# A change to a kernel

A Trainium2 kernel in Tile. Each change is traced through the code before it is run; then its result is given, and at the end why.

## The inputs

From the reference program:

~~~python
D_MODEL = 1024
BATCH = 1
SEQ = 512
DEPTH = 2
N_MIXERS = 2
S5_GROUP = 16
S5_GROUPS = D_MODEL // S5_GROUP
S5_STATE = 64
N_HEADS = 16
HEAD_DIM = D_MODEL // N_HEADS
IDX_HEADS = 8
IDX_DIM = 64
TOPK_MAX = 256
Q_BLOCK = 128
ROPE_THETA = 10000.0
D_FF = ((8 * D_MODEL // 3 + 255) // 256) * 256
N_S5 = (DEPTH + 1) // 2
N_DSA = DEPTH // 2
DSA_PROJ = 3 * D_MODEL + IDX_HEADS * IDX_DIM + IDX_DIM + IDX_HEADS
EPS = 1e-6
kernel_name = 'hybrid_s5_dsa_swiglu_trunk'
_drawn_inputs = setup_inputs
def setup_inputs(seed: int = 0) -> dict:
    key = jax.random.key(seed)
    ks = jax.random.split(key, 20)
    f32 = jnp.float32
    nrm = lambda k, shape, s: jax.random.normal(k, shape, f32) * s
    x = jax.random.normal(ks[0], (BATCH, SEQ, D_MODEL), f32)
    n_idx = jnp.arange(S5_STATE, dtype=f32)
    s5_lambda_re = -0.5 + nrm(ks[1], (N_S5, S5_GROUPS, S5_STATE), 0.01)
    s5_lambda_im = math.pi * n_idx[None, None, :] + nrm(ks[2], (N_S5, S5_GROUPS, S5_STATE), 0.01)
    s5_log_dt = jax.random.uniform(ks[3], (N_S5, S5_GROUPS), f32, math.log(1e-3), math.log(1e-1))
    s5_b_re = nrm(ks[4], (N_S5, S5_GROUPS, S5_STATE, S5_GROUP), (2 * S5_GROUP) ** -0.5)
    s5_b_im = nrm(ks[5], (N_S5, S5_GROUPS, S5_STATE, S5_GROUP), (2 * S5_GROUP) ** -0.5)
    s5_c_re = nrm(ks[6], (N_S5, S5_GROUPS, S5_GROUP, S5_STATE), (2 * S5_STATE) ** -0.5)
    s5_c_im = nrm(ks[7], (N_S5, S5_GROUPS, S5_GROUP, S5_STATE), (2 * S5_STATE) ** -0.5)
    s5_d = nrm(ks[8], (N_S5, D_MODEL), 1.0)
    s5_w_glu = nrm(ks[9], (N_S5, D_MODEL, 2 * D_MODEL), D_MODEL ** -0.5)
    dsa_w_in = nrm(ks[10], (N_DSA, D_MODEL, DSA_PROJ), D_MODEL ** -0.5)
    dsa_q_norm = 1.0 + nrm(ks[11], (N_DSA, HEAD_DIM), 0.02)
    dsa_k_norm = 1.0 + nrm(ks[12], (N_DSA, HEAD_DIM), 0.02)
    dsa_w_o = nrm(ks[13], (N_DSA, D_MODEL, D_MODEL), D_MODEL ** -0.5)
    ffn_w_gate_up = nrm(ks[14], (DEPTH, D_MODEL, 2 * D_FF), D_MODEL ** -0.5)
    ffn_w_down = nrm(ks[15], (DEPTH, D_FF, D_MODEL), D_FF ** -0.5)
    norm_mix = 1.0 + nrm(ks[16], (DEPTH, D_MODEL), 0.02)
    norm_ffn = 1.0 + nrm(ks[17], (DEPTH, D_MODEL), 0.02)
    return {'x': x, 's5_lambda_re': s5_lambda_re, 's5_lambda_im': s5_lambda_im, 's5_log_dt': s5_log_dt,
            's5_b_re': s5_b_re, 's5_b_im': s5_b_im, 's5_c_re': s5_c_re, 's5_c_im': s5_c_im,
            's5_d': s5_d, 's5_w_glu': s5_w_glu, 'dsa_w_in': dsa_w_in, 'dsa_q_norm': dsa_q_norm,
            'dsa_k_norm': dsa_k_norm, 'dsa_w_o': dsa_w_o, 'ffn_w_gate_up': ffn_w_gate_up,
            'ffn_w_down': ffn_w_down, 'norm_mix': norm_mix, 'norm_ffn': norm_ffn}
def setup_inputs(seed=0):
    import zlib
    import numpy as np
    out = dict(_drawn_inputs(seed))
    spreads = {}
    factors = {'s5_lambda_re': 8.0, 'dsa_q_norm': 8.0, 'dsa_k_norm': 8.0, 'norm_mix': 2.902}
    for name, (base, spread) in spreads.items():
        noise = np.random.default_rng([zlib.crc32(name.encode()), seed]).standard_normal(out[name].shape)
        drawn = base * np.exp(spread * noise) if base else spread * noise
        out[name] = jnp.asarray(drawn.astype(out[name].dtype))
    for name, factor in factors.items():
        out[name] = (out[name] * factor).astype(out[name].dtype)
    return out
~~~

## The kernel

This version passes the check below. Parts that the changes do not touch are left out, as marked.

~~~python
from contextlib import ExitStack
from functools import partial
import numpy as np
import concourse.bass as bass
import concourse.tile as tile
from concourse import mybir
from concourse.masks import make_identity
from concourse._compat import with_exitstack
F32 = mybir.dt.float32
F32R = mybir.dt.float32r
BF16 = mybir.dt.bfloat16
I32 = mybir.dt.int32
# ... lines 13 to 15 left out
PSUM = bass.MemoryType.PSUM
P = 128
D = 1024
S = 512
KT = D // P
FF = 2816
FT = FF // P
EPS = 1e-6
TB = S // P
G = 64
H16 = 16
SP = 64
GP = G // 2
T8 = 8
# ... lines 30 to 36 stand in the diff
LN2_LO = -2.12194440e-4
EXPC = (1.9875691500e-4, 1.3981999507e-3, 8.3334519073e-3, 4.1665795894e-2, 1.6666665459e-1, 5.0000001201e-1)
TWO_PI = 0.6366197723675814
PIO2 = (1.5703125, 4.837512969970703125e-4, 7.549789948768648e-8)
SINC = (-1.9515295891e-4, 8.3321608736e-3, -1.6666654611e-1)
COSC = (2.443315711809948e-5, -1.388731625493765e-3, 4.166664568298827e-2)
NH = 16
HD = 64
IH = 8
TOPK = 128
FILL = -1.0e30
GONE = -3.0e38
NEG = 2.0**100
AHEAD = 2
NA = 15
NB = 4
def rope_consts():
    inv = (10000.0 ** (-np.arange(0, HD, 2) / HD)).astype(np.float32)
    ang = np.arange(S, dtype=np.float32)[:, None] * inv[None, :]
# ... lines 56 to 61 stand in the diff
    def new(self, dt=F32):
        self.n += 1
        return self.pool.tile(self.shape, dt, name=f"{self.tag}{self.n}")
    def tt(self, a, b, op, out=None):
        out = self.new() if out is None else out
        self.eng.tensor_tensor(out, a, b, op=op)
        return out
    def mul(self, a, b, out=None):
        return self.tt(a, b, ALU.mult, out)
    def add(self, a, b, out=None):
        return self.tt(a, b, ALU.add, out)
    def sub(self, a, b, out=None):
        return self.tt(a, b, ALU.subtract, out)
    def ts(self, a, s1, s2, op0, op1=None, out=None):
        out = self.new() if out is None else out
        if op1 is None:
            self.eng.tensor_scalar(out, a, s1, None, op0=op0)
        else:
            self.eng.tensor_scalar(out, a, s1, s2, op0=op0, op1=op1)
        return out
    def stt(self, a, s, b, op0, op1, out=None):
# ... lines 83 to 128 stand in the diff
        self.mul(ar, br, t1)
        self.mul(ai, bi, t2)
        self.mul(ar, bi, t3)
        self.mul(ai, br, t4)
        return self.sub(t1, t2, outr), self.add(t3, t4, outi)
class Trunk:
    def __init__(self, tc, ctx):
        self.tc, self.nc = tc, tc.nc
        nc = tc.nc
        self.cp = ctx.enter_context(tc.tile_pool(name="const", bufs=1))
        self.xp = ctx.enter_context(tc.tile_pool(name="xp", bufs=1))
        self.hp = ctx.enter_context(tc.tile_pool(name="hp", bufs=1))
        self.wp = ctx.enter_context(tc.tile_pool(name="wp", bufs=3))
        self.ap = ctx.enter_context(tc.tile_pool(name="ap", bufs=1))
        self.tp = ctx.enter_context(tc.tile_pool(name="tp", bufs=2))
        self.pp = ctx.enter_context(tc.tile_pool(name="pp", bufs=4, space=PSUM))
        self.ident = self.cp.tile([P, P], F32, name="ident")
        make_identity(nc, self.ident)
        self.ones = self.cp.tile([P, P], F32, name="ones")
        nc.vector.memset(self.ones, 1.0)
        self.mean = self.cp.tile([P, 1], F32, name="mean")
        nc.vector.memset(self.mean, 1.0 / D)
        self.mhalf = self.cp.tile([P, 8], F32, name="mhalf")
        nc.vector.memset(self.mhalf, -0.5)
        self.x = None
        self.turn = 0
    def slot(self, tag, shape, name, dt=F32):
        return self.ap.tile(shape, dt, name=name, tag=tag)
    def scratch(self, k, shape, name, dt=F32):
        return self.xp.tile(shape, dt, name=name, tag=f"x{k}")
    def hslot(self, k, shape, name, dt=F32):
        return self.hp.tile(shape, dt, name=name, tag=f"h{k}")
    def tmp(self, tag, name=None):
        bufs = dict(A=2, B=2, ssq=1)[tag]
        return self.tp.tile([P, S], F32, name=name or tag, tag=tag, bufs=bufs)
    def acc(self, which=None):
        if which is None:
            self.turn = 1 - self.turn
            which = self.turn
        return self.pp.tile([P, S], F32, name=f"acc{which}", bufs=2)
    def tr(self):
        return self.pp.tile([P, S], F32, name="tr", bufs=2)
    def lg(self):
        return self.pp.tile([P, S], F32, name="lg", bufs=2)
    def wblock(self, src, nk, cols, lo_engine=None):
        nc = self.nc
        raw_t = self.wp.tile([P, KT * P], F32, name="w_raw", bufs=2)
        hi_t = self.wp.tile([P, KT * P], F32R, name="w_hi", bufs=3)
        lo_t = self.wp.tile([P, KT * P], F32R, name="w_lo", bufs=3)
        raw, hi, lo = (t[:, : nk * cols] for t in (raw_t, hi_t, lo_t))
        v = "p (k c) -> p k c"
        nc.sync.dma_start(out=raw.rearrange(v, k=nk), in_=src)
        nc.scalar.activation(hi, raw, AF.Copy)
        if lo_engine is None:
            nc.vector.tensor_tensor(lo, raw, hi, op=ALU.subtract)
        else:
            lo_engine.tensor_tensor(lo, raw, hi, op=ALU.subtract)
        return hi.rearrange(v, k=nk), lo.rearrange(v, k=nk)
    def mm3(self, out, whi, wlo, xx, start, stop):
        mm = self.nc.tensor.matmul
        mm(out, lhsT=whi, rhs=xx[:, 0], start=start, stop=False)
        mm(out, lhsT=whi, rhs=xx[:, 1], start=False, stop=False)
        mm(out, lhsT=wlo, rhs=xx[:, 0], start=False, stop=stop)
    def norm_split(self, gain):
# ... lines 193 to 195 left out
        for k in range(KT):
# ... lines 197 to 202 left out
            else:
                sq = self.tmp("A", "sq")
# ... lines 205 to 215 left out
    def rinv_bcast(self, rt):
# ... lines 217 to 220 left out
        pb = self.tr()
        nc.tensor.matmul(pb, lhsT=self.ones, rhs=diag, start=True, stop=True)
# ... lines 223 to 225 left out
    def ffn(self, gain, w_gu, w_dn, after=None):
# ... lines 227 to 232 left out
        for f in range(NA):
            a.append(("a", f))
        for f in range(NA, FT):
            a.append(("b", (f - NA) // 2, (f - NA) % 2))
        at, big = [], {}
        for f in range(FT):
            ps = []
            for off in (0, FF):
                whi, wlo = self.wblock(gu[:, :, off + f * P : off + (f + 1) * P], KT, P)
                pt = self.acc()
                for k in range(KT):
                    self.mm3(pt, whi[:, k], wlo[:, k], h[k], k == 0, k == KT - 1)
                ps.append(pt)
            g = self.tmp("A", "g")
            nc.vector.tensor_tensor(g, ps[0], rinv, op=ALU.mult)
            nc.scalar.activation(g, g, AF.Silu)
            u = self.tmp("B", "u")
            nc.vector.tensor_tensor(u, ps[1], rinv, op=ALU.mult)
            nc.vector.tensor_tensor(u, u, g, op=ALU.mult)
            if a[f][0] == "a":
                t = self.slot(f"a{f}", [P, 2, S], f"f{f}", F32R)
            else:
                _, i, j = a[f]
                if i not in big:
                    big[i] = self.slot(f"b{i}", [P, 2, 2, S], f"fb{i}", F32R)
                t = big[i][:, j]
            nc.scalar.activation(t[:, 0], u, AF.Copy)
            nc.vector.tensor_tensor(t[:, 1], u, t[:, 0], op=ALU.subtract)
            at.append(t)
        for d in range(KT):
            pt = self.acc()
            f0 = 0
            for n in (8, 7, 7):
                whi, wlo = self.wblock(dn[:, f0 : f0 + n, d * P : (d + 1) * P], n, P)
                for j in range(n):
                    f = f0 + j
                    self.mm3(pt, whi[:, j], wlo[:, j], at[f], f == 0, f == FT - 1)
                f0 += n
            if after is not None and d > 0:
                after(d - 1)
            nc.vector.tensor_tensor(self.x[d], pt, self.x[d], op=ALU.add)
# ... lines 274 to 286 stand in the diff
        hB = self.hslot(4, [P, 2, GP, H16], "hB")
        hC = self.hslot(5, [P, 2, GP, H16], "hC")
        Br, Bd, Bs = hB[:, 0], hB[:, 1], hC[:, 0]
        pst = [hC[:, 1].rearrange("p g h -> p (g h)").rearrange("p (k g) -> p k g", k=T8),
               self.tmp("ssq", "psti").rearrange("p (k g) -> p k g", k=T8)]
        Cst = self.hslot(6, [P, G, H16], "Cst")
        Csw = sp.tile([P, G, H16], F32, name="Csw")
        Dd = self.hslot(7, [P, D], "Dd")
        pwr = sp.tile([P, 9, GP], F32, name="pwr")
        pwi = sp.tile([P, 9, GP], F32, name="pwi")
        qr = sp.tile([P, T8, GP], F32, name="qr")
        qi = sp.tile([P, T8, GP], F32, name="qi")
        qs = sp.tile([P, T8, GP], F32, name="qs")
        ephr = sp.tile([P, 6, GP], F32, name="ephr")
        ephi = sp.tile([P, 6, 2, GP], F32, name="ephi")
        r8 = sp.tile([P, GP], F32, name="r8")
        lam = sp.tile([GP, 2, P], F32, name="lam")
        nc.sync.dma_start(out=lam[:, 0], in_=lre.rearrange("(gp g2) p -> gp (g2 p)", g2=2))
# ... lines 305 to 446 stand in the diff
            def tb(t):
                return t[:, gs].unsqueeze(2).to_broadcast(sh4)
            W = self.slot(f"a{8 + u % 2}", [P, 2, UGP, T8, H16], "W")
            k1 = self.scratch(0, sh4, "k1")
            k2 = self.scratch(1, sh4, "k2")
            V.tensor_tensor(k1, tb(Br), pw(qs), op=ALU.mult)
            V.tensor_tensor(k2, tb(Bs), pw(qi), op=ALU.mult)
# ... lines 454 to 483 stand in the diff
                n = 1 << i
                sh = [P, 2, UGP, n]
                e1t = sp.tile([P, 2, UGP, NCH // 2], F32, name="e1")
                e2t = sp.tile([P, 2, UGP, NCH // 2], F32, name="e2")
                e1, e2 = e1t[:, :, :, :n], e2t[:, :, :, :n]
                mr = ephr[:, i, gs].unsqueeze(1).unsqueeze(3).to_broadcast(sh)
                mi = ephi[:, i, :, gs].unsqueeze(3).to_broadcast(sh)
# ... lines 491 to 510 stand in the diff
            Eb = E[:, 0:1].to_broadcast(sh)
# ... lines 512 to 523 stand in the diff
            V.tensor_tensor(z2, z[:, ::-1], ES[:, ::-1], op=ALU.mult)
            for i in range(2):
                for g2 in range(2):
                    hs = slice(g2 * SP, (g2 + 1) * SP)
# ... lines 528 to 537 stand in the diff
                def tb(t):
# ... lines 539 to 556 stand in the diff
            yk = self.slot(f"a{u}", [P, 2, S], f"y{u}", F32R)
            pv = pt.rearrange("p (i c) -> p i c", c=NCH)
            hi = yk[:, 0].rearrange("p (c i) -> p i c", i=T8)
            lo = yk[:, 1].rearrange("p (c i) -> p i c", i=T8)
            AC.activation(hi, pv, AF.Copy)
# ... lines 562 to 593 stand in the diff
            r = self.slot(f"a{8 + t}", [P, D], f"xr{t}")
            nc.sync.dma_start(out=r, in_=xt[:, t])
            xr.append(r)
        self.x = []
        for k in range(KT):
            xk = self.xp.tile([P, S], F32, name=f"xk{k}", tag=f"x{k}")
            px = self.tr()
            for t in range(TB):
                PE.transpose(px[:, t * P : (t + 1) * P], xr[t][:, k * P : (k + 1) * P], ident)
            AC.activation(xk, px, AF.Copy)
            self.x.append(xk)
        for d in range(KT):
            ps = []
            for i in (1, 0):
                ps.append(glu_sum(d, i, cut[d, i], KT))
            sg = self.tmp("A", "sg")
            vl = self.tmp("B", "vl")
            V.tensor_tensor(sg, ps[0], part[d // 2][:, d % 2, 1], op=ALU.add)
            AC.activation(sg, sg, AF.Sigmoid)
            V.tensor_tensor(vl, ps[1], part[d // 2][:, d % 2, 0], op=ALU.add)
            V.tensor_tensor(vl, vl, sg, op=ALU.mult)
            V.tensor_tensor(self.x[d], self.x[d], vl, op=ALU.add)
        st.close()
    def rope(self, out, src, tab, t, nh, a, b):
        nc = self.nc
        H = HD // 2
        cosb = tab[:, t, 0:HD].unsqueeze(1).to_broadcast([P, nh, HD])
        nc.vector.tensor_tensor(a, src, cosb, op=ALU.mult)
        half = "p n (s d) -> p n s d"
        sinb = tab[:, t, HD : 2 * HD].rearrange("p (s d) -> p s d", s=2).unsqueeze(1).to_broadcast([P, nh, 2, H])
        nc.vector.tensor_tensor(b.rearrange(half, s=2), src.rearrange(half, s=2)[:, :, ::-1], sinb, op=ALU.mult)
        nc.vector.tensor_tensor(out, a, b, op=ALU.add)
    def dsa(self, gain, w_in, qg, kg, w_o, rope_ap):
        nc, tc = self.nc, self.tc
        V, PL, AC, PE = nc.vector, nc.gpsimd, nc.scalar, nc.tensor
        win = w_in.rearrange("(k p) f -> p k f", p=P)
        wo = w_o.rearrange("(k p) d -> p k d", p=P)
        st = ExitStack()
        sp = st.enter_context(tc.tile_pool(name="dsas", bufs=1, side="right", reuse_waits="tile"))
        h, rt = self.norm_split(gain)
        rtab = self.slot("b3", [P, 3, TB, 2 * HD], "rtab")
        nc.sync.dma_start(out=rtab[:, 0], in_=rope_ap.rearrange("(t p) c -> p t c", p=P))
        H = HD // 2
        for i, g in ((1, qg), (2, kg)):
            gbt = sp.tile([P, HD], F32, name=f"rope_g{i}")
            nc.sync.dma_start(out=gbt, in_=g.rearrange("(o d) -> o d", o=1).to_broadcast([P, HD]))
# ... lines 640 to 647 left out
        PL.affine_select(out=masks[0], in_=masks[0], compare_op=ALU.is_ge, fill=-NEG, base=0,
                         pattern=[[-1, P]], channel_multiplier=1)
        r2 = sp.tile([P, TB], F32, name="r2")
        V.tensor_tensor(r2, rt, rt, op=ALU.mult)
# ... lines 652 to 659 left out
        qi = [[big[:, 2 * e : 2 * e + 2] for e in range(2)]
              for big in (self.slot(f"b{i}", [P, 4, S], f"qi{i}", F32R) for i in range(2))]
        ki = self.slot("a12", [P, 2, S], "ki", F32R)
        def weights(c0, n):
            nk = min(KT, KT * P // n)
            out = []
            for k0 in range(0, KT, nk):
                m = min(nk, KT - k0)
                whi, wlo = self.wblock(win[:, k0 : k0 + m, c0 : c0 + n], m, n, PL)
                out += [(whi[:, j], wlo[:, j]) for j in range(m)]
            return out
        def project(w, t, n):
            pt = self.acc(proj_bank[0])
            ts = slice(t * P, (t + 1) * P)
# ... lines 674 to 709 left out
        def put_q(dst, ro, t, odd=1):
# ... lines 711 to 808 left out
        def outputs(s):
            if s == 2:
                return [self.slot(t, [P, 2, S], f"o{t}", F32R) for t in ("a10", "a11")]
            ob = self.slot({0: "b0", 1: "b1", 3: "b3"}[s], [P, 2, 2, S], f"ob{s}", F32R)
            return [ob[:, 0], ob[:, 1]]
        steps = [(s, b, i) for s in range(4) for b in range(TB) for i in range(4)]
# ... lines 815 to 829 left out
            sm = sp.tile([P, 1], F32, name="sm", bufs=4)
# ... lines 831 to 899 left out
        with tc.manual_schedule(engines={mybir.EngineType.PE}):
# ... lines 901 to 916 left out
        pt = self.tr()
# ... lines 918 to 947 left out
def kernel(**inputs):
# ... lines 949 to 957 left out
    for name, a in named.items():
        arrays[f"in_{name}_dram"] = a
        args.append(nc.dram_tensor(f"in_{name}_dram", a.shape, _mybir.dt.from_np(a.dtype), kind="ExternalInput").ap())
    for i, (shape, dtype) in enumerate(_OUTS):
        dt = _mybir.dt.from_np(_np.dtype(dtype))
        args.append(nc.dram_tensor(f"out_{i}_dram", shape, dt, kind="ExternalOutput").ap())
# ... lines 964 to 967 left out
~~~

## The check

Each version is built for the chip and then run in the instruction-level simulator with its race detector on. The run must end, and the outputs must be finite and agree with the reference within bounds. A version can fail by a data race, a semaphore race, a deadlock, NaN or inf, wrong values, a read of memory that it has not written, or a refusal by the build. The simulator fills memory that was never written with NaN and refuses most reads of bytes that still belong to an earlier tile. Tile gives a tile its slot at its first write; tiles of one tag take their slots in the order in which the code first writes them, while other ready work may be reordered; a deadlock over slots is found when the kernel is built. The race detector takes semaphore waits and drains, with what follows from them, as order. Queue order serves between TensorE's matmuls and transposes, except in the row-tile case below; on another engine it does not order a compute instruction's write after an earlier compute instruction's read, whatever the distance. It also counts as data races, when nothing orders them, two engines on one PSUM bank and 32-partition quadrant, reads included; two matmuls from different row tiles of one tiling mode into one bank and quadrant; and two Pool instructions in which different Q7 cores both read or both write the same 16 partitions, the cores being counted from each operand's start partition. A wait on an engine's compute instruction covers its earlier compute instructions. Most reads of SBUF or PSUM bytes last written under another tensor's name are refused, padding included.

## Change 1, to the kernel above

~~~diff
--- before.py
+++ after.py
@@ -30,7 +30,10 @@
 NCH = S // T8
 UN = 8
 UGP = GP // UN
-GLU_BLOCKS = (0, 0, 4, 4, 2, 2, 2, 2)
+GLU_BLOCKS = (0, 3, 3, 3, 2, 2, 2, 1)
+PIECES = ((0, 0), (1, 0), (2, 2), (4, 2), (3, 2), (4, 3), (5, 3), (4, 3))
+VADD = False
+GLO = False
 ROUND = 12582912.0
 LOG2E = 1.4426950408889634
 LN2_HI = 0.693359375
@@ -56,6 +59,16 @@
     cos = np.cos(ang).astype(np.float32)
     sin = np.sin(ang).astype(np.float32)
     return np.concatenate([cos, cos, -sin, sin], axis=1)
+def braid(*steps):
+    out, live = [None] * len(steps), list(enumerate(steps))
+    while live:
+        for it in list(live):
+            try:
+                next(it[1])
+            except StopIteration as e:
+                out[it[0]] = e.value
+                live.remove(it)
+    return out
 class Small:
     def __init__(self, eng, pool, shape, tag):
         self.eng, self.pool, self.shape, self.tag, self.n = eng, pool, list(shape), tag, 0
@@ -83,46 +96,82 @@
         out = self.new() if out is None else out
         self.eng.scalar_tensor_tensor(out, a, s, b, op0=op0, op1=op1)
         return out
-    def exp(self, x, out=None):
+    def exp_steps(self, x):
         x = self.ts(x, -87.0, 88.0, ALU.max, ALU.min)
+        yield
         n = self.ts(x, LOG2E, ROUND, ALU.mult, ALU.add)
+        yield
         self.ts(n, -ROUND, None, ALU.add, out=n)
+        yield
         r = self.stt(n, -LN2_HI, x, ALU.mult, ALU.add, x)
+        yield
         self.stt(n, -LN2_LO, r, ALU.mult, ALU.add, r)
+        yield
         ni = self.new(I32)
         self.eng.tensor_scalar(ni, n, 8388608.0, 127.0 * 8388608.0, op0=ALU.mult, op1=ALU.add)
         q = self.ts(r, EXPC[0], None, ALU.mult, out=n)
+        yield
         for cf in EXPC[1:] + (1.0,):
             self.stt(q, cf, r, ALU.add, ALU.mult, q)
-        return self.stt(q, 1.0, ni.bitcast(F32), ALU.add, ALU.mult, out)
-    def cos_sin(self, th):
+            yield
+        return self.stt(q, 1.0, ni.bitcast(F32), ALU.add, ALU.mult)
+    def exp(self, x):
+        return braid(self.exp_steps(x))[0]
+    def cos_sin_steps(self, th):
         n = self.ts(th, TWO_PI, ROUND, ALU.mult, ALU.add)
+        yield
         self.ts(n, -ROUND, None, ALU.add, out=n)
+        yield
         r = self.stt(n, -PIO2[0], th, ALU.mult, ALU.add)
+        yield
         self.stt(n, -PIO2[1], r, ALU.mult, ALU.add, r)
+        yield
         self.stt(n, -PIO2[2], r, ALU.mult, ALU.add, r)
+        yield
         r2 = self.mul(r, r)
+        yield
         s = self.ts(r2, SINC[0], SINC[1], ALU.mult, ALU.add)
+        yield
         k = self.ts(r2, COSC[0], COSC[1], ALU.mult, ALU.add)
+        yield
         m = self.ts(n, 0.25, ROUND, ALU.mult, ALU.add)
+        yield
         self.mul(s, r2, s)
+        yield
         self.mul(k, r2, k)
+        yield
         self.ts(m, -ROUND, None, ALU.add, out=m)
+        yield
         self.stt(s, SINC[2], r2, ALU.add, ALU.mult, s)
+        yield
         self.stt(k, COSC[2], r2, ALU.add, ALU.mult, k)
+        yield
         q = self.stt(m, -4.0, n, ALU.mult, ALU.add, m)
+        yield
         self.stt(s, 1.0, r, ALU.add, ALU.mult, s)
+        yield
         self.stt(k, -0.5, r2, ALU.add, ALU.mult, k)
+        yield
         aq = self.ts(q, -1.0, None, ALU.mult, out=n)
+        yield
         self.ts(k, 1.0, None, ALU.add, out=k)
+        yield
         self.tt(aq, q, ALU.max, aq)
+        yield
         cq = self.ts(aq, -1.0, 1.0, ALU.mult, ALU.add)
+        yield
         sq = self.ts(aq, -1.0, 2.0, ALU.mult, ALU.add)
+        yield
         self.mul(sq, q, sq)
+        yield
         c = self.mul(k, cq)
+        yield
         t = self.mul(s, sq)
+        yield
         s2 = self.mul(s, cq)
+        yield
         t2 = self.mul(k, sq)
+        yield
         return self.sub(c, t, c), self.add(s2, t2, s2)
     def cmul(self, ar, ai, br, bi, outr, outi, tmp):
         t1, t2, t3, t4 = tmp
@@ -274,13 +323,15 @@
         if after is not None:
             after(KT - 1)
     def s5(self, gain_row, x_ap, lre, lim, ldt, b_re, b_im, c_re, c_im, d_ap, w_glu):
-        nc = self.nc
+        nc, tc = self.nc, self.tc
         V, PL, AC, PE = nc.vector, nc.gpsimd, nc.scalar, nc.tensor
         ident = self.ident
-        tc = self.tc
         wg = w_glu.rearrange("(k p) f -> p k f", p=P)
         st = ExitStack()
         sp = st.enter_context(tc.tile_pool(name="s5s", bufs=1, side="right"))
+        manual = ExitStack()
+        E_ = mybir.EngineType
+        manual.enter_context(tc.manual_schedule(engines={E_.PE, E_.DVE, E_.Activation, E_.Pool}))
         U = [self.hslot(i, [P, 16, NCH], f"U{i}") for i in range(4)]
         def Ug(g):
             return U[g // 16][:, g % 16]
@@ -305,142 +356,180 @@
         nc.sync.dma_start(out=lam[:, 1], in_=lim.rearrange("(gp g2) p -> gp (g2 p)", g2=2))
         ldt2 = sp.tile([GP, 2], F32, name="ldt2")
         nc.sync.dma_start(out=ldt2, in_=ldt.rearrange("(gp g2) -> gp g2", g2=2))
-        bst = []
-        for i, a in enumerate((b_re, b_im)):
-            t = self.slot(f"b{i}", [GP, P, H16], f"braw{i}")
-            nc.sync.dma_start(out=t, in_=a.rearrange("(gp g2) p h -> gp (g2 p) h", g2=2))
-            bst.append(t)
-        xc = []
-        xv = x_ap.rearrange("(c j) d -> c j d", j=T8)
-        for j in range(T8):
-            t = self.slot(f"a{j}", [NCH, D], f"xc{j}")
-            nc.sync.dma_start(out=t, in_=xv[:, j])
-            xc.append(t)
+        bst = [self.slot(f"b{i}", [GP, P, H16], f"braw{i}") for i in range(2)]
+        xc = [self.slot(f"a{4 + j}", [P, D], f"xc{j}") for j in range(T8 // 2)]
+        xv = x_ap.rearrange("(c e j) d -> e c j d", e=2, j=T8 // 2)
+        def load_x(j):
+            for e in range(2):
+                nc.sync.dma_start(out=xc[j][e * NCH : (e + 1) * NCH], in_=xv[e, :, j])
         gb = self.slot("a12", [P, GP, 2, H16], "gb")
+        craw = self.slot("b2", [P, 8, 3, SP], "craw")
+        nc.sync.dma_start(out=bst[0], in_=b_re.rearrange("(gp g2) p h -> gp (g2 p) h", g2=2))
+        load_x(0)
+        nc.sync.dma_start(out=bst[1], in_=b_im.rearrange("(gp g2) p h -> gp (g2 p) h", g2=2))
         nc.sync.dma_start(out=gb.rearrange("p a b c -> p (a b c)"),
                           in_=gain_row.rearrange("(o d) -> o d", o=1).to_broadcast([P, D]))
-        craw = self.slot("b2", [P, 8, 3, SP], "craw")
+        for j in range(1, 4):
+            load_x(j)
         for i, a in ((0, c_re), (1, c_im), (2, c_re)):
             nc.sync.dma_start(out=craw[:, :, i], in_=a.rearrange("g h p -> (g h) p").rearrange("(q r) p -> r q p", q=8))
         nc.sync.dma_start(out=Dd, in_=d_ap.rearrange("(o d) -> o d", o=1).to_broadcast([P, D]))
         sgn = sp.tile([P, 1], F32, name="sgn")
         V.memset(sgn[:SP], 1.0)
         V.memset(sgn[SP:], -1.0)
+        warm = sp.tile([P, 1], F32, name="warm")
+        AC.activation(warm, self.mean, AF.Gelu_apprx_tanh)
+        NG = UGP * 2 * H16
+        CZ = [sp.tile([P, 2, UGP, 2, H16], F32, name=f"Cz{i}") for i in range(2)]
+        MM = [self.slot(f"a{10 + i}", [P, T8, NG], f"M{i}") for i in range(2)]
+        RT = self.scratch(7, [P, 2, UGP, NCH], "RT")
+        for i in range(2):
+            PL.memset(CZ[i], 0.0)
+            PL.memset(MM[i], 0.0)
+        PL.memset(RT, 0.0)
         ldb = sp.tile([GP, 2, SP], F32, name="ldb")
         V.tensor_copy(ldb, ldt2.unsqueeze(2).to_broadcast([GP, 2, SP]))
-        pp = self.tr()
+        pp = self.lg()
         PE.transpose(pp[:, 0:GP], lam[:, 0], ident[:GP, :GP])
         PE.transpose(pp[:, GP : 2 * GP], lam[:, 1], ident[:GP, :GP])
         PE.transpose(pp[:, 2 * GP : 3 * GP], ldb.rearrange("p a b -> p (a b)"), ident[:GP, :GP])
         prm = sp.tile([P, 3, GP], F32, name="prm")
         V.tensor_copy(prm.rearrange("p a b -> p (a b)"), pp[:, : 3 * GP])
-        sm = Small(V, sp, [P, GP], "sm")
-        cm = [sm.new() for _ in range(4)]
-        lr, li = prm[:, 0], prm[:, 1]
-        dt = sm.exp(prm[:, 2])
-        er = sm.exp(sm.mul(lr, dt))
-        co, si = sm.cos_sin(sm.mul(li, dt))
-        V.memset(pwr[:, 0], 1.0)
-        V.memset(pwi[:, 0], 0.0)
-        ar = sm.mul(er, co, pwr[:, 1])
-        ai = sm.mul(er, si, pwi[:, 1])
-        den = sm.mul(lr, lr, cm[0])
-        d2 = sm.mul(li, li, cm[1])
-        a1 = sm.ts(ar, -1.0, None, ALU.add)
-        rd = sm.add(den, d2, cm[2])
-        V.reciprocal(rd, rd)
-        fr = sm.mul(a1, lr)
-        t1 = sm.mul(ai, li, cm[0])
-        fi = sm.mul(ai, lr)
-        t2 = sm.mul(a1, li, cm[1])
-        sm.add(fr, t1, fr)
-        sm.sub(fi, t2, fi)
-        sm.mul(fr, rd, fr)
-        sm.mul(fi, rd, fi)
-        pwt = self.scratch(3, [P, 4, 4, GP], "pwt")
-        for k0, n in ((1, 1), (2, 2), (4, 4)):
-            sc = Small(V, sp, [P, n, GP], f"pw{n}_")
-            tmp = [pwt[:, i, :n] for i in range(4)]
-            mr = pwr[:, k0].unsqueeze(1).to_broadcast([P, n, GP])
-            mi = pwi[:, k0].unsqueeze(1).to_broadcast([P, n, GP])
-            sc.cmul(pwr[:, 1 : 1 + n], pwi[:, 1 : 1 + n], mr, mi,
-                    pwr[:, k0 + 1 : k0 + 1 + n], pwi[:, k0 + 1 : k0 + 1 + n], tmp)
-        sc = Small(V, sp, [P, T8, GP], "qf")
-        qt = self.scratch(4, [P, 2, T8, GP], "qt")
-        q3 = self.scratch(3, [P, 2, T8, GP], "q3")
-        sc.cmul(pwr[:, 0:T8], pwi[:, 0:T8], fr.unsqueeze(1).to_broadcast([P, T8, GP]),
-                fi.unsqueeze(1).to_broadcast([P, T8, GP]), qr, qi, [qt[:, 0], qt[:, 1], qs, q3[:, 0]])
-        V.tensor_tensor(qs, qr, qi, op=ALU.add)
+        ss = sp.tile([P, T8 // 2], F32, name="ss")
+        def square_tokens(j):
+            junk = self.slot("a14", [P, D], "junk")
+            AC.activation(junk, xc[j], AF.Square, accum_out=ss[:, j : j + 1])
         bi = self.scratch(2, [P, GP, H16], "bi")
         for i, t in ((0, Br), (1, bi)):
             pb = self.tr()
             for h in range(H16):
                 PE.transpose(pb[:, h * GP : (h + 1) * GP], bst[i][:, :, h], ident[:GP, :GP])
+            square_tokens(i)
+            AC.activation(t, pb.rearrange("p (h g) -> p g h", h=H16), AF.Copy)
             for g2 in range(2):
                 hs = slice(g2 * SP, (g2 + 1) * SP)
-                V.tensor_tensor(t[hs], pb[hs].rearrange("p (h g) -> p g h", h=H16), gb[hs, :, g2], op=ALU.mult)
-        V.tensor_tensor(Bs, Br, bi, op=ALU.add)
-        V.tensor_tensor(Bd, bi, Br, op=ALU.subtract)
-        e = er
-        for i in range(3):
-            e = sm.mul(e, e, r8 if i == 2 else e)
-        sg = Small(PL, sp, [P, GP], "sg")
-        cg = [sg.new() for _ in range(4)]
-        for i in range(3):
-            co, si = sg.cmul(co, si, co, si, ephr[:, 0] if i == 2 else co, ephi[:, 0, 1] if i == 2 else si, cg)
-        for i in range(1, 6):
-            sg.cmul(ephr[:, i - 1], ephi[:, i - 1, 1], ephr[:, i - 1], ephi[:, i - 1, 1], ephr[:, i], ephi[:, i, 1], cg)
-        PL.tensor_scalar(ephi[:, :, 0], ephi[:, :, 1], -1.0, None, op0=ALU.mult)
+                PL.tensor_tensor(t[hs], t[hs], gb[hs, :, g2], op=ALU.mult)
+        square_tokens(2)
+        square_tokens(3)
         for q in range(0, 8, 4):
             for i, t in ((0, Cst), (1, Csw)):
-                pc = self.tr()
+                pc = self.tr() if i else self.lg()
                 for k in range(4):
                     PE.transpose(pc[:, k * P : (k + 1) * P], craw[:, q + k, i : i + 2].rearrange("p a b -> p (a b)"), ident)
                 AC.activation(t[:, q * 8 : (q + 4) * 8].rearrange("p g h -> p (g h)"), pc, AF.Copy, scale=sgn)
-        for i in range(2):
-            for g2 in range(2):
-                src = slice(g2 * SP, (g2 + 1) * SP)
-                dst = slice(i * SP, (i + 1) * SP)
-                AC.activation(pst[0][dst, :, g2::2], pwr[src, 1 : 1 + T8], AF.Copy)
-                AC.activation(pst[1][dst, :, g2::2], pwi[src, 1 : 1 + T8], AF.Copy, scale=(-1.0, 1.0)[i])
-        V.tensor_tensor(Dd, Dd, gb.rearrange("p a b c -> p (a b c)"), op=ALU.mult)
-        dv = Dd.rearrange("p (g h) -> p g h", h=H16)
-        PL.affine_select(out=dv, in_=dv, compare_op=ALU.is_equal, fill=0.0, base=-(P - H16),
-                         pattern=[[0, G], [-1, H16]], channel_multiplier=1)
-        ss = sp.tile([NCH, T8], F32, name="ss")
-        for j in range(T8):
-            junk = self.slot("a14", [NCH, D], "junk")
-            AC.activation(junk, xc[j], AF.Square, accum_out=ss[:, j : j + 1])
+        sm = Small(V, sp, [P, GP], "sm")
+        cm = [sm.new() for _ in range(4)]
+        lr, li = prm[:, 0], prm[:, 1]
+        den = sm.mul(lr, lr, cm[0])
+        d2 = sm.mul(li, li, cm[1])
+        dt = sm.exp(prm[:, 2])
+        rd = sm.add(den, d2, cm[2])
+        V.reciprocal(rd, rd)
+        er, (co, si) = braid(sm.exp_steps(sm.mul(lr, dt)), sm.cos_sin_steps(sm.mul(li, dt)))
+        ar = sm.mul(er, co, pwr[:, 1])
+        ai = sm.mul(er, si, pwi[:, 1])
         V.tensor_scalar(ss, ss, 1.0 / D, EPS, op0=ALU.mult, op1=ALU.add)
-        rj = sp.tile([NCH, T8], F32, name="rj")
-        PL.tensor_tensor(rj, ss, self.mhalf[:NCH, :T8], op=ALU.pow)
-        def tokens(q):
-            xn = self.slot(("b0", "b1")[q % 2], [NCH, 8, T8, H16], "xn")
-            for j in range(T8):
-                i_ = xc[j][:, q * P : (q + 1) * P].rearrange("p (g h) -> p g h", h=H16)
-                if j % 4:
-                    AC.activation(xn[:, :, j], i_, AF.Copy, scale=rj[:, j : j + 1])
+        rj = sp.tile([P, T8 // 2], F32, name="rj")
+        PL.tensor_tensor(rj, ss, self.mhalf[:, : T8 // 2], op=ALU.pow)
+        PL.tensor_tensor(Bs, Br, bi, op=ALU.add)
+        PL.tensor_tensor(Bd, bi, Br, op=ALU.subtract)
+        sq2 = sm.new()
+        a2, a4 = ([sm.new(), sm.new()] for _ in range(2))
+        pwt = self.scratch(3, [P, 4, 4, GP], "pwt")
+        qwt = self.scratch(4, [P, 4, 4, GP], "qwt")
+        def times(tr, ti, s0, d0, n, mr, mi, tag, tmp):
+            sc = Small(V, sp, [P, n, GP], tag)
+            mr, mi = (m.unsqueeze(1).to_broadcast([P, n, GP]) for m in (mr, mi))
+            s, d = slice(s0, s0 + n), slice(d0, d0 + n)
+            t1, t2, t3, t4 = (tmp[:, i, :n] for i in range(4))
+            for o, x, y in ((t1, tr, mr), (t2, ti, mi), (t3, tr, mi), (t4, ti, mr)):
+                sc.mul(x[:, s], y, o)
+                yield
+            sc.sub(t1, t2, tr[:, d])
+            yield
+            sc.add(t3, t4, ti[:, d])
+            yield
+        def input_powers():
+            a1 = sm.ts(ar, -1.0, None, ALU.add)
+            t1 = sm.mul(ai, li, cm[0])
+            yield
+            fi = sm.mul(ai, lr)
+            fr = sm.mul(a1, lr)
+            t2 = sm.mul(a1, li, cm[1])
+            sm.add(fr, t1, fr)
+            yield
+            sm.sub(fi, t2, fi)
+            sm.mul(fr, rd, qr[:, 0])
+            yield
+            sm.mul(fi, rd, qi[:, 0])
+            mul = [ar, ai]
+            for n, nxt in ((1, a2), (2, a4), (4, None)):
+                if nxt is not None:
+                    sm.mul(mul[0], mul[0], cm[3])
+                    sm.mul(mul[1], mul[1], sq2)
+                    yield
+                yield from times(qr, qi, 0, n, n, *mul, f"qw{n}_", qwt)
+                if nxt is not None:
+                    sm.stt(mul[0], 2.0, mul[1], ALU.mult, ALU.mult, nxt[1])
+                    sm.sub(cm[3], sq2, nxt[0])
+                    yield
+                    mul = nxt
+            V.tensor_tensor(qs, qr, qi, op=ALU.add)
+        sq = [sm.new() for _ in range(2)]
+        cs = [(sm.new(), sm.new()) for _ in range(2)]
+        def rotation(co, si):
+            e = er
+            for i in range(8):
+                lv = i - 2
+                s2 = sm.mul(si, si, sq[i % 2])
+                o = (ephr[:, lv], ephi[:, lv, 1]) if lv >= 0 else cs[i]
+                yield
+                if lv >= 0:
+                    sm.stt(co, -2.0, si, ALU.mult, ALU.mult, ephi[:, lv, 0])
+                    yield
+                sm.stt(co, 2.0, si, ALU.mult, ALU.mult, o[1])
+                yield
+                sm.ts(s2, -2.0, 1.0, ALU.mult, ALU.add, o[0])
+                yield
+                if i < 3:
+                    e = sm.mul(e, e, r8 if i == 2 else e)
+                co, si = o
+        braid(input_powers(), rotation(co, si))
+        xn = [self.slot(f"b{1 - i}", [P, G // 2, T8 // 2, H16], f"xn{i}") for i in range(2)]
+        def normal(q):
+            for j in range(T8 // 2):
+                AC.activation(xn[q // 4][:, q % 4 * 8 : q % 4 * 8 + 8, j],
+                              xc[j][:, q * P : (q + 1) * P].rearrange("p (g h) -> p g h", h=H16),
+                              AF.Copy, scale=rj[:, j : j + 1])
+        def tokens(q, dve=()):
+            pu = self.tr()
+            for i in range(4):
+                g = q % 4 * 8 + 2 * i
+                PE.transpose(pu[:, i * P : (i + 1) * P], xn[q // 4][:, g : g + 2].rearrange("p g j h -> p (g j h)"), ident)
+            uv = U[q // 2][:, q % 2 * 8 : q % 2 * 8 + 8].rearrange("p (i g2) c -> p i g2 c", g2=2)
+            pv = pu.rearrange("p (i e c) -> p i e c", i=4, e=2)
+            for n, (g2, e) in enumerate(((0, 0), (0, 1), (1, 0), (1, 1))):
+                o, i_ = uv[e * NCH : (e + 1) * NCH, :, g2], pv[g2 * NCH : (g2 + 1) * NCH, :, e]
+                if n in dve:
+                    V.tensor_copy(o, i_)
                 else:
-                    V.tensor_scalar(xn[:, :, j], i_, rj[:, j : j + 1], None, op0=ALU.mult)
-            pu = self.tr()
-            for g in range(8):
-                PE.transpose(pu[:, g * NCH : (g + 1) * NCH], xn[:, g].rearrange("p j h -> p (j h)"), ident[:NCH, :NCH])
-            AC.activation(U[q // 2][:, (q % 2) * 8 : (q % 2 + 1) * 8].rearrange("p g c -> p (g c)"), pu, AF.Copy)
-        NG = UGP * 2 * H16
-        MM = []
-        CZ = []
-        for i in range(2):
-            m = self.slot(f"a{10 + i}", [P, T8, NG], f"M{i}")
-            PL.memset(m, 0.0)
-            MM.append(m)
-            cz = sp.tile([P, 2, UGP, 2, H16], F32, name=f"Cz{i}")
-            PL.memset(cz, 0.0)
-            CZ.append(cz)
-        RT = self.scratch(7, [P, 2, UGP, NCH], "RT")
-        PL.memset(RT, 0.0)
-        y = []
+                    AC.activation(o, i_, AF.Copy)
+        def powers():
+            V.tensor_copy(pwr[:, 2], a2[0])
+            V.tensor_copy(pwi[:, 2], a2[1])
+            for n, m in ((2, a2), (4, a4)):
+                for _ in times(pwr, pwi, 1, 1 + n, n, *m, f"pw{n}_", pwt):
+                    pass
+        def output_powers():
+            for i in range(2):
+                for g2 in range(2):
+                    src = slice(g2 * SP, (g2 + 1) * SP)
+                    dst = slice(i * SP, (i + 1) * SP)
+                    AC.activation(pst[0][dst, :, g2::2], pwr[src, 1 : 1 + T8], AF.Copy)
+                    AC.activation(pst[1][dst, :, g2::2], pwi[src, 1 : 1 + T8], AF.Copy, scale=(-1.0, 1.0)[i])
         sh4 = [P, UGP, T8, H16]
-        def unit_tables(u):
+        flat = "p s h -> p (s h)"
+        def tables(u):
             gs = slice(u * UGP, (u + 1) * UGP)
             def pw(t):
                 return t[:, ::-1, gs].rearrange("p k g -> p g k").unsqueeze(3).to_broadcast(sh4)
@@ -454,30 +543,49 @@
             V.tensor_tensor(W[:, 0], k1, k2, op=ALU.subtract)
             V.tensor_tensor(k2, tb(Bd), pw(qr), op=ALU.mult)
             V.tensor_tensor(W[:, 1], k1, k2, op=ALU.add)
+            return W
+        def turned(W):
             WT = self.slot("a12", [P, 2, UGP, P], "WT")
             for i in range(2):
                 pt = self.tr()
                 for j in range(UGP):
-                    PE.transpose(pt[:, j * P : (j + 1) * P], W[:, i, j].rearrange("p s h -> p (s h)"), ident)
+                    PE.transpose(pt[:, j * P : (j + 1) * P], W[:, i, j].rearrange(flat), ident)
                 AC.activation(WT[:, i].rearrange("p a b -> p (a b)"), pt, AF.Copy)
+            return WT
+        def chunk_inputs(u, WT):
+            ps = self.lg()
+            S4 = ps.rearrange("p (i g c) -> p i g c", i=2, g=UGP)
+            for i in range(2):
+                for j in range(UGP):
+                    for g2 in range(2):
+                        hs = slice(g2 * SP, (g2 + 1) * SP)
+                        PE.matmul(S4[hs, i, j], lhsT=WT[:, i, j, hs], rhs=Ug((u * UGP + j) * 2 + g2),
+                                  start=True, stop=True)
+            return S4
+        def spread(u):
             cz = CZ[u % 2]
             for i in range(2):
                 for g2 in range(2):
                     AC.activation(cz[g2 * SP : (g2 + 1) * SP, i, :, g2],
                                   Cst[i * SP : (i + 1) * SP, u * 8 + g2 : u * 8 + 8 : 2], AF.Copy)
+        def lags(u, W):
+            cz = CZ[u % 2]
             pk = self.tr()
             for j in range(UGP):
                 o = pk[:, j * 2 * H16 : (j + 1) * 2 * H16]
                 for i in range(2):
-                    PE.matmul(o, lhsT=W[:, i, j].rearrange("p s h -> p (s h)"),
-                              rhs=cz[:, i, j].rearrange("p a b -> p (a b)"), start=i == 0, stop=i == 1)
+                    PE.matmul(o, lhsT=W[:, i, j].rearrange(flat), rhs=cz[:, i, j].rearrange("p a b -> p (a b)"),
+                              start=i == 0, stop=i == 1)
+            return pk
+        def lags_out(u, pk):
             Kd = sp.tile([P, NG], F32, name="Kd", bufs=2)
             V.tensor_tensor(Kd, pk[:, :NG], Dd[:, u * NG : (u + 1) * NG], op=ALU.add)
             M = MM[u % 2]
             for i in range(T8):
                 nc.sync.dma_start(out=M[0 : (i + 1) * H16, i], in_=Kd[(T8 - 1 - i) * H16 : P])
+        def turns(u):
+            gs = slice(u * UGP, (u + 1) * UGP)
             E = self.tp.tile([P, 2, UGP, NCH], F32, name="E", tag="A")
-            ES = self.tp.tile([P, 2, UGP, NCH], F32, name="ES", tag="B")
             PL.memset(E[:, 0, :, 0:1], 1.0)
             PL.memset(E[:, 1, :, 0:1], 0.0)
             for i in range(6):
@@ -491,20 +599,18 @@
                 PL.tensor_tensor(e1, E[:, :, :, :n], mr, op=ALU.mult)
                 PL.tensor_tensor(e2, E[:, ::-1, :, :n], mi, op=ALU.mult)
                 PL.tensor_tensor(E[:, :, :, n : 2 * n], e1, e2, op=ALU.add)
+            return E
+        def turns_out(u, E):
+            gs = slice(u * UGP, (u + 1) * UGP)
+            ES = self.tp.tile([P, 2, UGP, NCH], F32, name="ES", tag="B")
             AC.activation(ES[:, 0], E[:, 1], AF.Copy)
             AC.activation(ES[:, 1], E[:, 1], AF.Copy, scale=-1.0)
             AC.activation(RT[:, u % 2, :, 1:], r8[:, gs].unsqueeze(2).to_broadcast([P, UGP, NCH - 1]), AF.Copy)
-            return WT, M, E, ES
-        def unit_scan(u, WT, M, E, ES):
-            ps = self.lg()
-            S4 = ps.rearrange("p (i g c) -> p i g c", i=2, g=UGP)
-            for i in range(2):
-                for j in range(UGP):
-                    for g2 in range(2):
-                        hs = slice(g2 * SP, (g2 + 1) * SP)
-                        PE.matmul(S4[hs, i, j], lhsT=WT[:, i, j, hs], rhs=Ug((u * UGP + j) * 2 + g2),
-                                  start=True, stop=True)
+            return ES
+        def scan(u, S4, E, ES):
             sh = [P, 2, UGP, NCH]
+            X = self.scratch(5 + u % 2, [P, UGP, 2, NCH], "X")
+            PL.memset(X[:, :, :, 0:1], 0.0)
             z1 = self.scratch(2, sh, "z1")
             z2 = self.scratch(3, sh, "z2")
             z = self.scratch(4, sh, "z")
@@ -512,12 +618,9 @@
             V.tensor_tensor(z1, S4, Eb, op=ALU.mult)
             V.tensor_tensor(z2, S4[:, ::-1], ES, op=ALU.mult)
             V.tensor_tensor(z1, z1, z2, op=ALU.add)
-            fl = "p i g c -> p (i g c)"
             for i in range(2):
                 V.tensor_tensor_scan(z[:, i].rearrange("p g c -> p (g c)"), RT[:, u % 2].rearrange("p g c -> p (g c)"),
                                      z1[:, i].rearrange("p g c -> p (g c)"), 0.0, ALU.mult, ALU.add)
-            X = self.scratch(5 + u % 2, [P, UGP, 2, NCH], "X")
-            PL.memset(X[:, :, :, 0:1], 0.0)
             z1 = self.scratch(2, sh, "z1")
             z2 = self.scratch(3, sh, "z2")
             V.tensor_tensor(z1, z, Eb, op=ALU.mult)
@@ -528,10 +631,8 @@
                     V.tensor_tensor(X[i * SP : (i + 1) * SP, :, g2, 1:], z1[hs, i, :, : NCH - 1],
                                     z2[hs, i, :, : NCH - 1], op=ALU.add)
             return X
-        def unit_out(u, X, M):
+        def readout(u, eng):
             VV = self.slot("a13", [P, 8, T8, H16], "VV")
-            Mv = M.rearrange("p i (g h) -> p i g h", h=H16)
-            yg = self.slot("a14", [NCH, T8, 8, H16], "yg")
             for b in range(2):
                 g0 = u * 8 + b * 4
                 v = VV[:, b * 4 : b * 4 + 4]
@@ -539,18 +640,27 @@
                     return t[:, g0 : g0 + 4].unsqueeze(2).to_broadcast(sh4)
                 def pw(t):
                     return t[:, :, g0 : g0 + 4].rearrange("p k g -> p g k").unsqueeze(3).to_broadcast(sh4)
-                k2 = self.scratch(1, sh4, "k2")
-                V.tensor_tensor(v, tb(Cst), pw(pst[0]), op=ALU.mult)
-                V.tensor_tensor(k2, tb(Csw), pw(pst[1]), op=ALU.mult)
-                V.tensor_tensor(v, v, k2, op=ALU.add)
-                py = self.acc()
-                for j in range(4):
-                    o = py[:NCH, j * P : (j + 1) * P]
-                    PE.matmul(o, lhsT=Ug(g0 + j), rhs=Mv[:, :, b * 4 + j], start=True, stop=False)
-                    PE.matmul(o, lhsT=X[:, b * 2 + j // 2, j % 2], rhs=v[:, j].rearrange("p i h -> p (i h)"),
-                              start=False, stop=True)
-                AC.activation(yg[:, :, b * 4 : b * 4 + 4].rearrange("p i g h -> p g i h"),
-                              py[:NCH].rearrange("p (g i h) -> p g i h", g=4, i=T8), AF.Gelu_apprx_tanh)
+                k3 = self.scratch(5 + max(u % 2, u == 0), sh4, "k3")
+                eng.tensor_tensor(v, tb(Cst), pw(pst[0]), op=ALU.mult)
+                eng.tensor_tensor(k3, tb(Csw), pw(pst[1]), op=ALU.mult)
+                (PL if VADD else eng).tensor_tensor(v, v, k3, op=ALU.add)
+            return VV
+        def within(u, b):
+            Mv = MM[u % 2].rearrange("p i (g h) -> p i g h", h=H16)
+            py = self.acc()
+            for j in range(4):
+                PE.matmul(py[:NCH, j * P : (j + 1) * P], lhsT=Ug(u * 8 + b * 4 + j), rhs=Mv[:, :, b * 4 + j],
+                          start=True, stop=False)
+            return py
+        def across(u, b, py, X, VV):
+            for j in range(4):
+                PE.matmul(py[:NCH, j * P : (j + 1) * P], lhsT=X[:, b * 2 + j // 2, j % 2],
+                          rhs=VV[:, b * 4 + j].rearrange("p i h -> p (i h)"), start=False, stop=True)
+        def gelu(b, py, yg):
+            AC.activation(yg[:, :, b * 4 : b * 4 + 4].rearrange("p i g h -> p g i h"),
+                          py[:NCH].rearrange("p (g i h) -> p g i h", g=4, i=T8), AF.Gelu_apprx_tanh)
+        y = []
+        def out(u, yg):
             pt = self.tr()
             for i in range(T8):
                 PE.transpose(pt[:, i * NCH : (i + 1) * NCH], yg[:, i].rearrange("p g h -> p (g h)"), ident[:NCH, :NCH])
@@ -562,32 +672,92 @@
             V.tensor_tensor(lo, pv, hi, op=ALU.subtract)
             y.append(yk)
         part, cut = {}, {}
+        order = [(d, i) for d in reversed(range(KT)) for i in range(2)]
+        cuts = [u for u in range(UN) for _ in range(GLU_BLOCKS[u])]
+        cut.update(zip(order, cuts))
+        ready = []
+        def fetch():
+            n = len(ready)
+            if n < len(order):
+                d, i = order[n]
+                ready.append(self.wblock(wg[:, 0 : cuts[n], i * D + d * P : i * D + (d + 1) * P], cuts[n], P,
+                                         PL if GLO else None))
+        def glu_parts():
+            for n, (d, i) in enumerate(order):
+                whi, wlo = ready[n]
+                if d // 2 not in part:
+                    part[d // 2] = self.slot(f"b{d // 2}", [P, 2, 2, S], "part")
+                pt = self.acc()
+                for k in range(cuts[n]):
+                    self.mm3(pt, whi[:, k], wlo[:, k], y[k], k == 0, k == cuts[n] - 1)
+                    if k < cuts[n] - 1:
+                        yield
+                AC.activation(part[d // 2][:, d % 2, i], pt, AF.Copy)
+                fetch()
+                yield
         def glu_sum(d, i, k0, k1):
             whi, wlo = self.wblock(wg[:, k0:k1, i * D + d * P : i * D + (d + 1) * P], k1 - k0, P)
             pt = self.acc()
             for k in range(k0, k1):
                 self.mm3(pt, whi[:, k - k0], wlo[:, k - k0], y[k], k == k0, k == k1 - 1)
             return pt
-        def glu_part(d, i, k):
-            if d // 2 not in part:
-                part[d // 2] = self.slot(f"b{d // 2}", [P, 2, 2, S], "part")
-            AC.activation(part[d // 2][:, d % 2, i], glu_sum(d, i, 0, k), AF.Copy)
-            cut[d, i] = k
-        todo = [(d, i) for d in reversed(range(KT)) for i in range(2)]
+        fill = glu_parts()
+        def filler(n):
+            for _ in range(n):
+                next(fill, None)
+        normal(0)
         tokens(0)
-        tab = unit_tables(0)
+        spread(0)
+        E = turns(0)
+        W = tables(0)
+        WT = turned(W)
+        S4 = chunk_inputs(0, WT)
+        pk = lags(0, W)
+        ES = turns_out(0, E)
+        PL.tensor_tensor(Dd, Dd, gb.rearrange("p a b c -> p (a b c)"), op=ALU.mult)
+        dv = Dd.rearrange("p (g h) -> p g h", h=H16)
+        PL.affine_select(out=dv, in_=dv, compare_op=ALU.is_equal, fill=0.0, base=-(P - H16),
+                         pattern=[[0, G], [-1, H16]], channel_multiplier=1)
+        powers()
+        output_powers()
+        VV = readout(0, PL)
+        lags_out(0, pk)
+        normal(1)
+        tokens(1)
+        Wn = tables(1)
+        fetch()
+        fetch()
         for u in range(UN):
-            nxt = unit_tables(u + 1) if u + 1 < UN else None
-            if u == 0:
-                tokens(1)
-            X = unit_scan(u, *tab)
-            if u == 0:
-                for q in range(2, UN):
-                    tokens(q)
-            for _ in range(GLU_BLOCKS[u]):
-                glu_part(*todo.pop(0), u)
-            unit_out(u, X, tab[1])
-            tab = nxt
+            last = u + 1 == UN
+            X = scan(u, S4, E, ES)
+            pieces = GLU_BLOCKS[u] * u
+            fa, fb = PIECES[u]
+            filler(fa)
+            yg = self.slot("a14", [NCH, T8, 8, H16], "yg")
+            py = [within(u, b) for b in range(2)]
+            for b in range(2):
+                across(u, b, py[b], X, VV)
+                gelu(b, py[b], yg)
+            if not last:
+                if u:
+                    Wn = tables(u + 1)
+                WT = turned(Wn)
+            filler(fb)
+            out(u, yg)
+            if not last:
+                S4 = chunk_inputs(u + 1, WT)
+                spread(u + 1)
+                pk = lags(u + 1, Wn)
+                E = turns(u + 1)
+                ES = turns_out(u + 1, E)
+                VV = readout(u + 1, V)
+                lags_out(u + 1, pk)
+                if u + 2 < UN:
+                    normal(u + 2)
+                    tokens(u + 2)
+                    W = Wn
+            filler(pieces - fa - fb)
+        manual.close()
         xr = []
         xt = x_ap.rearrange("(t p) d -> p t d", p=P)
         for t in range(TB):
~~~

### Trace

1. The hunks, in order.
 - Constants: `GLU_BLOCKS` is redistributed; `PIECES`, `VADD`, `GLO` are new.
 - `braid` and the generators `exp_steps` and `cos_sin_steps`: the same arithmetic, interleaved on DVE.
 - `s5` head: `tc.manual_schedule` over PE, DVE, Activation and Pool, closed after the unit loop.
 - Loads: `xc` becomes four `[P, D]` tiles in tags a4..a7 (was eight in a0..a7); braw in b0/b1, craw in b2, gb in a12.
 - Setup: `CZ`, `MM` (a10, a11) and `RT` move earlier; a Gelu warm-up is added; `pp` moves to the `lg` banks.
 - Powers: `times`, `input_powers`, `rotation`, `powers`.
 - Tokens: `normal(q)` and `tokens(q)`, with `xn` in b1 and b0.
 - Unit code is split into `tables`, `turned`, `chunk_inputs`, `spread`, `lags`, `lags_out`, `turns`, `turns_out`, `scan`, `readout`, `within`, `across`, `gelu`, `out`.
 - GLU: a generator `glu_parts` with `fetch`, and a new order for the unit loop.

2. Constants. The blocks sum to 0+3+3+3+2+2+2+1 = 16, which equals the 16 entries of `order`. `cuts` is [1,1,1,2,2,2,3,3,3,4,4,5,5,6,6,7]. A part with cut c yields c times, so unit u owns `GLU_BLOCKS[u] * u` pieces: 0,3,6,9,8,10,12,7. Remainders after `fa` and `fb` are 0,2,2,3,3,3,4,0, none negative. Parts therefore end on unit boundaries. A piece of cut u reads y[0..u-1], appended by `out(0..u-1)` in earlier iterations. Closed.

3. Generators. Could braiding `exp_steps` with `cos_sin_steps` overwrite a shared tile? Every intermediate comes from `self.new()` with its own number, and in-place outputs stay inside one generator. Closed. In `input_powers`, `t1 = sm.mul(ai, li, cm[0])` overwrites `den`, but `rd = sm.add(den, d2, cm[2])` came earlier. `rotation` alone writes `er` after `ar` and `ai` are taken. Closed.

4. `times(qr, qi, 0, n, n, ...)` for n = 1, 2, 4: sources 0:1, 0:2, 0:4; destinations 1:2, 2:4, 4:8. Index 0 is written by `sm.mul(fr, rd, qr[:, 0])` and its partner. `powers` copies a2 into index 2, then fills 3:5 from 1:3 and 5:9 from 1:5. No slice of `pwr` 1..8 is read unwritten. `pwr[:, 0]` is no longer written, and no printed line reads it now. Closed.

5. PSUM. acc0 and acc1 have two buffers each and alternate. The most that is live is one open GLU accumulator and two `py`, so at most two fall on one name. `pk` in `tr` is drained by `lags_out` before the next `tokens`. Closed.

6. Tag a12. `WT = turned(W)` for unit 0 first writes a12 on Activation, while `gb` is still read by the later-coded `PL.tensor_tensor(Dd, Dd, gb...)`. Is that a cycle? Pool work before it is the resets, the `Br`/`bi` gain products, `rj`, `Bs`, `Bd` and `turns(0)`. These need DVE results and Activation copies coded before `turned`. Pool reaches the Dd product without WT, so Activation merely waits. Closed by engine order: the release comes from a different queue.

7. Tags b0..b3. `part[1]` takes b1 first at n = 8 (d = 3), in unit 3; xn0 is last read by `tokens(3)` in unit 1. `part[0]` takes b0 at n = 12 (d = 1). Unit 5 has ten pieces, 4 then 3 then 3, and n = 12 is copied out at its tenth piece, in the last `filler`. `normal(7)` and `tokens(7)`, the last users of xn1, stand just before that `filler`. This fits exactly. Closed.

8. Scratch x5/x6. In unit u, X is in x5+u%2 and `readout(u + 1, V)` uses the other tag. At the start, k3 of units 0 and 1 both use x6 while X(0) is in x5. Closed.

9. Tags a0..a7. Does any y tile need a slot that `xc` still holds? The writer is `yk = self.slot(f"a{u}", [P, 2, S], f"y{u}", F32R)` with `AC.activation(hi, pv, AF.Copy)` as first write. The pool is `tile_pool(name="ap", bufs=1)`, so each tag has one slot.
 - Units 0..3: y0..y3 go to a0..a3, which nothing in s5 now uses beforehand. Free.
 - Unit 4: y4 goes to a4, the slot of `xc[0]`, from `self.slot(f"a{4 + j}", [P, D], f"xc{j}")`.

10. Readers of `xc[0]`: `square_tokens(0)` once, and each `normal(q)` through `xc[j][:, q * P : (q + 1) * P]` for j = 0..3. The calls are normal(0) and normal(1) before the loop, then `normal(u + 2)`: q = 2 at u = 0, 3 at 1, 4 at 2, 5 at 3, 6 at 4, 7 at 5. At u = 4, `out(u, yg)` is coded before `normal(6)`; normal(7) is an iteration later. So when y4 is first written, eight column blocks of `xc[0]` have had only six reads, q = 0..5.

11. Can Activation get past this? Both the first write of y4 and the reads of normal(6) and normal(7) are `AC.activation`. The list in `manual_schedule` contains `E_.Activation`, and `manual.close()` stands only after the loop, so Activation keeps code order. The write of y4 waits for the release of `xc[0]`; that waits for normal(6) and normal(7); these stand behind the write on the same engine. This is a closed cycle. Without the manual order, the scheduler could have hoisted the normals. The former code ran every `tokens(q)` in unit 0, ahead of `unit_out`, so it had no such inversion.

12. Could another buffer of a4 satisfy it? `slot` passes no `bufs`, and the pool has one. Could the y write overlay live bytes instead? Tile gives the slot only after the earlier tile's release, so the result is a wait and not a race. Units 5 to 7 are not reached.

13. Operands. Pool works only on SBUF tiles in the new lines (`t[hs]`, `Bs`, `Bd`, `Dd`, VV), so no PSUM operand reaches it. The narrow `uv` copies write 64 partitions from 64 partitions of PSUM on Activation. The tag sizes agree: `[P, D]` is 4 KiB like `[P, 2, S]`, and xn is 8 KiB like the part tiles. No refusal is seen in these before the slot cycle.

14. Weighing. The arithmetic, GLU accounting, b tags, PSUM and a12 all close. The a4 cycle depends on no timing: one slot, one in-order engine, with the writer ahead of the last two readers. The forecast is a deadlock over slots, found while the kernel is scheduled at build, at the first write of y4. The one uncertainty is that the body of `manual_schedule` is not printed.

Verdict before the run: it deadlocks (chance of passing: 5 in 100).

### Result

The version deadlocked.

~~~text
DeadlockException: Deadlock detected!
Tile xr2_2112 (needed by I-2113, InstDMACopy from kernel.py::765) is waiting for a slot of tag 'a10' of pool 'ap' (bufs=1); all of that tag's slots are held by M0_145.
Tile xr3_2114 (needed by I-2115, InstDMACopy from kernel.py::765) is waiting for a slot of tag 'a11' of pool 'ap' (bufs=1); all of that tag's slots are held by M1_146.
Tile y4_1493 (needed by I-1494, InstActivation from kernel.py::671) is waiting for a slot of tag 'a4' of pool 'ap' (bufs=1); all of that tag's slots are held by xc0_117.
Tile w_raw_1823 (needed by I-1826, InstDMACopy from kernel.py::229) is waiting for a slot of tag 'w_raw' (without tag= or offset=, a tile's tag is its name) of pool 'wp' (bufs=2); all of that tag's slots are held by w_raw_1605, w_raw_1688.
If the tiles on a line above must be live at the same time, raise bufs= for their tag or give some of them another tag.
  line 1134, in kernel: with _tile.TileContext(nc, schedule_with_timeline_sim=True) as tc:
~~~

## Trying a fix

Step 11 names the cycle. `y4_1493` needs a4 from `xc0_117`, while `normal(6)` and `normal(7)` stand behind `out(4)` on in-order Activation. The same slip meets a5 in unit 5. Both reads must precede `out(4)`; the M0, M1 and `w_raw` lines look like followers.

~~~diff
--- before.py
+++ after.py
@@ -409,5 +409,5 @@
             for g2 in range(2):
                 hs = slice(g2 * SP, (g2 + 1) * SP)
-                PL.tensor_tensor(t[hs], t[hs], gb[hs, :, g2], op=ALU.mult)
+                V.tensor_tensor(t[hs], t[hs], gb[hs, :, g2], op=ALU.mult)
         square_tokens(2)
         square_tokens(3)
@@ -646,13 +646,11 @@
                 (PL if VADD else eng).tensor_tensor(v, v, k3, op=ALU.add)
             return VV
-        def within(u, b):
+        def within(u, b, j, py):
             Mv = MM[u % 2].rearrange("p i (g h) -> p i g h", h=H16)
-            py = self.acc()
-            for j in range(4):
-                PE.matmul(py[:NCH, j * P : (j + 1) * P], lhsT=Ug(u * 8 + b * 4 + j), rhs=Mv[:, :, b * 4 + j],
-                          start=True, stop=False)
-            return py
+            PE.matmul(py[:NCH, j * P : (j + 1) * P], lhsT=Ug(u * 8 + b * 4 + j), rhs=Mv[:, :, b * 4 + j],
+                      start=True, stop=False)
         def across(u, b, py, X, VV):
             for j in range(4):
+                within(u, b, j, py)
                 PE.matmul(py[:NCH, j * P : (j + 1) * P], lhsT=X[:, b * 2 + j // 2, j % 2],
                           rhs=VV[:, b * 4 + j].rearrange("p i h -> p (i h)"), start=False, stop=True)
@@ -735,5 +733,5 @@
             filler(fa)
             yg = self.slot("a14", [NCH, T8, 8, H16], "yg")
-            py = [within(u, b) for b in range(2)]
+            py = [self.acc() for _ in range(2)]
             for b in range(2):
                 across(u, b, py[b], X, VV)
@@ -754,5 +752,7 @@
                 lags_out(u + 1, pk)
                 if u + 2 < UN:
-                    normal(u + 2)
+                    if u < 3:
+                        normal(2 * u + 2)
+                        normal(2 * u + 3)
                     tokens(u + 2)
                     W = Wn
~~~

Units 0 to 2 now finish all normals, so a4 and a5 free before `out(4)`. Two hidden faults are mended too: each `start=True` in `within` clears its bank's bits, so `across` would overwrite earlier columns; pairing the matmuls prevents that. The gain products at partition 64 used Pool cores 0 to 3 beside full-width Pool work on cores 4 to 7; Vector takes them. Space and unprinted ordering remain the risk. Chance of passing: 77 in 100.

The patched version passed the check.

The run confirms that the slot deadlock is gone; the patched version was not run on a chip. It cures the fault by moving the reads and adds no wait to quiet the check. It gives up two parts of the change: `within` for both banks ahead of `across`, and Pool's gain products. "Two hidden faults are mended" claims too much: no run shows that the move to Vector was needed.

## Why change 1 failed

Deciding rule: Tile gives a single-slot tag to a new tile only after the earlier tile's last use, while an engine under `manual_schedule` keeps code order. A reader coded behind the new tile's first write on that engine can therefore never run. The order comes from the code, the held slot from the message. In the kernel before the change, every `tokens(q)` stood ahead of the first `unit_out`, so no such reader was left.

Rule for the second hazard, by the Trainium skill's PSUM page: a `start=True` matmul clears the written bits of its whole bank on the quadrants it writes, so an open group there overwrites at its next matmul. The earlier kernel closed each pair before the next start, and the patch does so again. No run showed this hazard alone.

On a chip. The build stops while the instructions are being ordered, so no program exists and nothing reaches a chip.

The trace in hindsight. The forecast was right. Steps 9 to 11 decided it, and the result settles step 14's doubt about the unprinted `manual_schedule`.

Step 11, "ran every `tokens(q)` in unit 0", is false: `tokens(0)` ran before the loop, and q = 1 to 7 ran in unit 0. The ordering argument survives.

Step 14, which lists PSUM among the parts that "all close", is false there. Step 5 counted buffers but not written bits. `within` issues four `start=True` matmuls into one bank on partitions 0 to 63. When `across` runs, the bits of j = 0, 1, 2 are clear, so it overwrites their first products; only j = 3 adds. On a chip, wrong values would likely follow.

Step 13 asked only which memory Pool reaches and did not count its cores. The gain product that starts at partition 64 uses other cores on those partitions than the full-width Pool work around it, which the check counts as a race only when nothing orders the two.

To carry over. When reads of a setup tile are moved into a loop under a manual engine order, list for each single-slot tag the uses of the old tile and the first write of the new one. Check that no such use follows that write on the same engine, or waits on another engine for work that follows it. When one loop of matmul pairs is split in two, check which `start=True` clears the bits of groups still open in that bank.
